# A change to a kernel

A Trainium2 kernel in Tile. Each change is traced through the code before it is run; then its result is given, and at the end why.

## The inputs

From the reference program:

~~~python
D_MODEL = 1024
BATCH = 1
SEQ = 512
DEPTH = 1
N_META = 16
D_FF = 2816
RET_HEADS = 4
RET_DK = 256
RET_DV = 512
RET_CHUNK = 128
ATT_HEADS = 8
ATT_DH = 128
IDX_HEADS = 8
IDX_DH = 64
TOPK_MAX = 256
DSA_QBLOCK = 32
ROPE_THETA = 10000.0
EPS = 1e-6
RET_QK = RET_HEADS * RET_DK
RET_V = RET_HEADS * RET_DV
ATT_W = ATT_HEADS * ATT_DH
IDX_Q = IDX_HEADS * IDX_DH
IN_SPLITS = (RET_QK, RET_QK, RET_V, RET_V, ATT_W, ATT_W, ATT_W, IDX_Q, IDX_DH, IDX_HEADS, D_MODEL, D_MODEL)
D_IN = sum(IN_SPLITS)
kernel_name = 'hybrid_retention_dsa_macaron'
_drawn_inputs = setup_inputs
def setup_inputs(seed: int = 0) -> dict:
    key = jax.random.key(seed)
    ks = jax.random.split(key, 16)
    f32 = jnp.float32
    def dense(k, fan_in, fan_out):
        return jax.random.normal(k, (DEPTH, fan_in, fan_out), f32) * fan_in ** -0.5
    def gain(k, shape):
        return 1.0 + 0.02 * jax.random.normal(k, shape, f32)
    return {
        'x': jax.random.normal(ks[0], (BATCH, SEQ, D_MODEL), f32),
        'meta_tokens': jax.random.normal(ks[1], (N_META, D_MODEL), f32),
        'ffn1_norm': gain(ks[2], (DEPTH, D_MODEL)),
        'ffn1_w_gate': dense(ks[3], D_MODEL, D_FF),
        'ffn1_w_up': dense(ks[4], D_MODEL, D_FF),
        'ffn1_w_down': dense(ks[5], D_FF, D_MODEL),
        'mix_norm': gain(ks[6], (DEPTH, D_MODEL)),
        'w_in': dense(ks[7], D_MODEL, D_IN),
        'w_ret_out': dense(ks[8], RET_V, D_MODEL),
        'w_att_out': dense(ks[9], ATT_W, D_MODEL),
        'w_mix_out': dense(ks[10], D_MODEL, D_MODEL),
        'ffn2_norm': gain(ks[11], (DEPTH, D_MODEL)),
        'ffn2_w_gate': dense(ks[12], D_MODEL, D_FF),
        'ffn2_w_up': dense(ks[13], D_MODEL, D_FF),
        'ffn2_w_down': dense(ks[14], D_FF, D_MODEL),
        'final_norm': gain(ks[15], (D_MODEL,)),
    }
def setup_inputs(seed=0):
    import zlib
    import numpy as np
    out = dict(_drawn_inputs(seed))
    spreads = {}
    factors = {'ffn1_norm': 5.001, 'mix_norm': 3.563, 'ffn2_norm': 7.467, 'final_norm': 2.86}
    for name, (base, spread) in spreads.items():
        noise = np.random.default_rng([zlib.crc32(name.encode()), seed]).standard_normal(out[name].shape)
        drawn = base * np.exp(spread * noise) if base else spread * noise
        out[name] = __import__('jax').numpy.asarray(drawn.astype(out[name].dtype))
    for name, factor in factors.items():
        out[name] = (out[name] * factor).astype(out[name].dtype)
    return out
~~~

## The kernel

This version passes the check below. Parts that the changes do not touch are left out, as marked.

~~~python
import math
from contextlib import ExitStack
import numpy as np
import concourse.bass as bass
import concourse.tile as tile
from concourse import mybir
from concourse.masks import make_identity
from concourse._compat import with_exitstack
F32 = mybir.dt.float32
F32R = mybir.dt.float32r
AF = mybir.ActivationFunctionType
ALU = mybir.AluOpType
PSUM = bass.MemoryType.PSUM
DRAM = bass.MemoryType.DRAM
P = 128
D = 1024
KD = D // P
S = 512
# ... lines 19 to 68 left out
def kernel_body(ctx: ExitStack, tc: tile.TileContext, x, meta, g1, wg1, wu1, wd1, gm,
# ... lines 70 to 77 left out
    def pool(name, bufs=1, space=None, side=None):
# ... lines 79 to 82 left out
    cpool = ctx.enter_context(tc.tile_pool(name="cpool", bufs=1))
# ... lines 84 to 92 left out
    mhalf = cpool.tile([P, 5], F32, name="mhalf")
    nc.gpsimd.memset(mhalf, -0.5)
# ... lines 95 to 184 left out
    def rstd_of(col, n, dim, dst, sp, psum, tail):
        nb = -(-n // P)
        ms = sp.tile([P, 5], F32, tag="ms", name="ms", bufs=2)
        nc.vector.tensor_scalar(ms[:, :nb], col[:, :nb], 1.0 / dim, EPS, ALU.mult, ALU.add)
        r = sp.tile([P, 5], F32, tag="rcol", name="rcol", bufs=2)
        nc.gpsimd.tensor_tensor(r[:, :nb], ms[:, :nb], mhalf[:, :nb], ALU.pow)
# ... lines 191 to 201 left out
        for c0 in range(0, n, S):
            cs = slice(c0, min(c0 + S, n))
            for i, part in enumerate((hi, lo)):
                nc.tensor.matmul(ps[:, cs], ones_r, part[:, cs], start=i == 0, stop=i == 1)
# ... lines 206 to 286 left out
    class Sevens:
# ... lines 288 to 293 left out
        def room(self, name):
# ... lines 295 to 334 left out
        def add_t(self, n, a, b):
            self.ts[n] = self.room(("g", "st")[n % 2 == 0])
# ... lines 337 to 407 left out
        def pair_steps(self, f, soon):
            d, th = {}, self.th
            def take_gate(i, ps, other):
                if i == 0:
                    d["g"], d["st"] = self.room("g"), self.room("st")
# ... lines 413 to 421 left out
            def take_up(i, ps, other):
                if i == 0:
                    d["u"] = self.room("g")
# ... lines 425 to 453 left out
    if True:
# ... lines 455 to 551 left out
        with tc.manual_schedule(engines={mybir.EngineType.PE, mybir.EngineType.Activation, mybir.EngineType.DVE}):
            pss = [pair_tile("psg"), pair_tile("psg")]
            keep_busy(10)
            nc.scalar.activation(junk[:, :4], mhalf[:, :4], AF.Square)
# ... lines 556 to 650 left out
        with tc.manual_schedule(engines=BUSY):
# ... lines 652 to 654 left out
            part = halves(psus[1])[0]
            mm3(part[:1], w1, xs, KD)
# ... lines 657 to 659 left out
            mm3(part[1:], w1, xs, KD)
# ... lines 661 to 880 left out
        def enter_mixer():
# ... lines 882 to 887 left out
            tp["make"] = lambda: room("tmp")[:, :T]
            dv["norm"] = rstd_steps(late["s"], T, D, late["R"], fp, lambda: mm_tile("psn"))
            dv["q"], dv["s"] = (place(t) for t in ("s2", "s1"))
        def room(name):
            return dv["pool"].tile([P, 1024], F32, tag="rm", name=name, bufs=4)
# ... lines 893 to 921 left out
        def add_ts(n, a, b):
            ts[n] = room("ts").rearrange("p (k t) -> p k t", k=4)
# ... lines 924 to 998 left out
        def rope_ops(at, cols):
            a, b = (p[0].bitcast(F32) for p in at)
            cs, sn = (t[:, cols] for t in tables)
            t1, t2 = (room("rope")[:, : cols.stop - cols.start] for _ in range(2))
# ... lines 1003 to 1019 left out
        class Values:
# ... lines 1021 to 1054 left out
            def last_tokens(self):
# ... lines 1056 to 1062 left out
                r = room("rest")[:, : 4 * P]
# ... lines 1064 to 1070 left out
            def steps(self, nxt, beside):
# ... lines 1072 to 1074 left out
                def step(i):
# ... lines 1076 to 1080 left out
                    def run(w, lower):
# ... lines 1082 to 1097 left out
                        if i in (1, 5, 7):
                            d[i] = room("part")
# ... lines 1100 to 1111 left out
                        if i == 13:
                            r = room("part")
# ... lines 1114 to 1121 left out
        def gate_step(c0, i):
# ... lines 1123 to 1125 left out
            def run(w, lower):
# ... lines 1127 to 1129 left out
                t = room("gate")[:, :S]
# ... lines 1131 to 1252 left out
    def place_tails(i):
        for r, part in ((0, 0), (32, 0), (64, 1)):
            nc.gpsimd.dma_start(tp["v"][r : r + NM].bitcast(F32).rearrange("q (c d) -> q c d", c=4),
                                vd[i, part].rearrange("(c q) d -> q c d", q=32)[:NM])
# ... lines 1257 to 1324 left out
    if True:
        TT = nc.vector.tensor_tensor
        heads = [dict(t=[], sg=[], o=[]) for _ in range(RH)]
# ... lines 1328 to 1434 left out
        def weighted(ps, vb, prob):
            for kb in range(4):
                vh, vl = (part[:, kb * P : (kb + 1) * P] for part in vb[:2])
# ... lines 1438 to 1441 left out
        def weigh(h, c):
# ... lines 1443 to 1451 left out
            TT(t, ps, d["sg"][c], ALU.mult)
# ... lines 1453 to 1457 left out
        def silu(h, ps):
            sg = rt.tile([P, S], F32, tag="sg", name="sg", bufs=4)
            nc.scalar.activation(sg, ps, AF.Silu)
            heads[h]["sg"].append(sg)
        def norm_sums(h):
# ... lines 1463 to 1466 left out
            ms = rt.tile([P, 5], F32, tag="ms", name="ms", bufs=2)
            nc.vector.tensor_scalar(ms[:, :4], col[:, :4], 1.0 / DV, EPS, ALU.mult, ALU.add)
            r = d["rcol"] = rt.tile([P, 5], F32, tag="rcol", name="rcol", bufs=2)
            nc.gpsimd.tensor_tensor(r[:, :4], ms[:, :4], mhalf[:, :4], ALU.pow)
# ... lines 1471 to 1477 left out
        def norm_all(h):
            d = heads[h]
            ps = sm_tile("psn")
            for i, part in enumerate(d["diag"]):
                nc.tensor.matmul(ps, ones_r, part, start=i == 0, stop=i == 1)
# ... lines 1483 to 1676 left out
        def keep_gate(ps):
            t = rt.tile([P, S], F32, tag="sg", name="gate", bufs=4)
# ... lines 1679 to 1807 left out
    def out_tile_goes_on(w, ps, k):
        mm3([(ps, slice(0, S))], [part[:, k:] for part in w], lambda _: ao_parts[k], 1, False, True, True)
# ... lines 1810 to 2023 left out
                    lower()
                    lower()
                    pending.insert(0, taken)
                fetch(h)
                if h == 1:
                    values_raw(5)
                if h == 2:
                    values_parts(5)
                if h == 4:
                    place_tails(5)
            def out_step(i, w, lower):
                if i == 2:
                    out_ = weigh_v(AH - 1)
                    for a in psats:
                        out_tile_goes_on(*a, KD - 2)
                    out_()()
                    for a in psats:
                        out_tile_goes_on(*a, KD - 1)
                    ps = sm_tile("psat")
                    mm3([(ps, slice(0, S))], w, lambda k: ao_parts[k], KD)
                    psats.append((w, ps))
                    return
                catch_up()
                ps = sm_tile("psat") if i else mm_tile("psat")[:, :S]
                mm3([(ps, slice(0, S))], w, lambda k: ao_parts[k], KD - 2, onto=True)
                psats.append((w, ps))
                if i == 0:
                    lower()
                    lower()
                for low in come_back(((0, 1), (2, 3))[i]):
                    low()
            at_step.update({"first": first_step, "query": query_step, "key": key_step, "gate": gate_step_,
                            "scored gate": scored_gate, "weighed gate": weighed_gate, "out": out_step})
            vs = []
            place_tails(4)
            with tc.manual_schedule(engines=BUSY):
                for _ in pipe:
                    pass
        mo_cols, mo_first = Cols(w_mo, 0, KD), []
        mgs = ExitStack()
        mgp = mgs.enter_context(pool("mgp", 1, side="right"))
        mg = []
        with pool("ou") as ou:
            tp.update(pool=ou, bufs=3)
            for c in range(2):
                t = ou.tile([P, S], F32, tag="gate", name="gate", bufs=1)
                nc.scalar.dma_start(t, gd[c])
                gate_acc(c, t)
            for c in range(KD):
                if c < len(psats):
                    ps = psats[c][1]
                else:
                    raw_pinned[:] = [True]
                    w = ao_cols.next()
                    ps = sm_tile("psat")
                    mm3([(ps, slice(0, S))], w, lambda k: ao_parts[k], KD)
                    if c == KD - 1:
                        mo_first += [mo_cols.next() for _ in range(2)]
                t = ou.tile([P, S], F32, tag="sa", name="sa", bufs=3)
                nc.scalar.dma_start(t, gd[KD + c])
                nc.vector.scalar_tensor_tensor(t, t, 1.0, ps, ALU.add, ALU.mult)
                if c in doubled:
                    nc.vector.tensor_tensor(t, t, acc_r[c], ALU.add)
                else:
                    nc.vector.scalar_tensor_tensor(t, t, 0.5, acc_r[c], ALU.mult, ALU.add)
                mh = mgp.tile([P, S], F32R, tag=f"mh{c}", name="mh")
                ml = mgp.tile([P, S], F32R, tag=f"ml{c}", name="ml")
                if c in doubled:
                    nc.scalar.activation(mh, t, AF.Copy, scale=0.5)
                    nc.vector.scalar_tensor_tensor(ml, t, 0.5, mh.bitcast(F32), ALU.mult, ALU.subtract)
                else:
                    split(t, mh, ml)
                mg.append((mh, ml))
    rtabs.close()
    f1s.close()
    units_on = ExitStack()
    f2w = units_on.enter_context(pool("f2w"))
    f2 = {}
    ssum3 = block_room("R")
    def pair_of(tag):
# ... lines 2104 to 2111 stand in the diff
        return lambda: pool_order(lo, src, accum_op=ALU.add)
    def parts(v, odd=False, how=in_two):
        if odd:
            hi, lo = (f2["odd"].tile([P, 2, S], F32R, tag=t, name=t, bufs=2) for t in ("dhi", "dlo"))
        else:
            hi, lo = (wpool.tile([P, 1024 + WPAD], F32R, tag=t, name=t, bufs=3)[:, :1024].rearrange("p (k c) -> p k c", k=2)
                      for t in ("whi", "wlo"))
        return hi, lo, how(v, hi, lo)
    def by_token(v):
        return v.rearrange("p (q x) -> p q x", x=32)
    class Unit:
        PRODUCTS = [("11", "B11", "X"), ("12", "B21", "Z"), ("s2", "T2", "X"), ("s1", "T1", "Y"),
                    ("21", "T3", "X"), ("12", "B22", "Y"), ("22", "T4", "X")]
        LOADS = {4: (("11", 0),), 5: (("21", 0),), 6: (("11", 2),), 7: (("22", 0), ("12", 0)), 8: (("21", 2),),
                 10: (("12", 2),), 11: (("22", 2),)}
        SUMS = {1: ((1, 2),), 2: ((3, 0),), 4: ((4, 0),), 5: ((3, 2),), 7: ((4, 2),)}
        FIRST_SUMS = {1: ((1, 2),), 3: ((3, 0),), 5: ((4, 0), (3, 2)), 7: ((4, 2),)}
        SPLITS = {0: ((2, 1), (4, 1)), 1: ((2, 0),), 2: ((1, 0), (1, 1)), 4: ((3, 0), (3, 1)), 7: ((4, 0),)}
        def __init__(self, u, prev):
            self.u, self.prev, self.q, self.d = u, prev, {}, {}
        def source(self, n, j):
            r0 = (int(n[1]) - 1) * 4 * P + j * P
            w = (wg2, wu2)[int(n[0]) - 1]
            return w[r0 : r0 + 2 * P, self.u * S : (self.u + 1) * S].rearrange("(k p) c -> p k c", p=P)
        def load(self, n, j, how=nc.sync.dma_start):
            if (n, j) not in self.q:
                self.q[n, j] = self.room(n, j)
            how(self.q[n, j], self.source(n, j))
        def room(self, n, j):
            if self.u in (1, 3) and (n, j) in (("12", 0), ("21", 0)):
                return f2["extra"][:, int(n[0]) - 1]
            return pair_of(f"w{n}{j}")
        def added_load(self, j):
            t = self.q["s1", j] = pair_of(f"s1{j}")
            in_order(t, self.source("21", j))
            pool_order(t, self.source("22", j), accum_op=ALU.add)
        def sums(self, n, j):
            q, TT = self.q, nc.vector.tensor_tensor
            if n == 0:
                q["s1", j] = pair_of(f"s1{j}")
                TT(q["s1", j], q["21", j], q["22", j], ALU.add)
            elif n == 1:
                q["s2", j] = pair_of(f"s2{j}")
                TT(q["s2", j], q["s1", j], q["11", j], ALU.subtract)
            elif n == 3:
                TT(q["21", j], q["11", j], q["21", j], ALU.subtract)
            else:
                TT(q["12", j], q["12", j], q["s2", j], ALU.subtract)
        def tokens(self, name, k, t):
            ts = slice(t * P, (t + 1) * P)
            if name[0] == "T":
                return [p[:, int(name[1]) - 1, k, ts] for p in f2["tt"]]
            k, t = k + 4 * (name[1] == "2"), t + 2 * (name[2] == "2")
            return [p[:, t * P : (t + 1) * P] for p in xs(k)]
        def is_far(self, i):
            return i % 2 == 0 and (self.u > 0 or i in (6, 8, 10))
        def ahead(self, i):
            if not self.is_far(i):
                return 3
            return 5 if self.u else 4
        def upper(self, i):
            v = self.q[self.PRODUCTS[i // 2][0], i % 2 * 2]
            return parts(v, i % 2 == 1 and (self.u > 0 or i > 1), (in_two, in_two_by_pool)[self.is_far(i)])
        def run(self, i, w, lower):
            d = self.d
            _, name, bank_ = self.PRODUCTS[i // 2]
            j, onto = i % 2 * 2, i // 2 in (2, 4, 5, 6)
            if i in (0, 2, 6):
                d[bank_] = mm2(f"psv{bank_}").rearrange("p (t c) -> p t c", t=2)
            for n, which in enumerate(((0, 1), (2,)) if self.is_far(i) else ((0, 1, 2),)):
                for t in range(2):
                    for k in range(2):
                        xh, xl = self.tokens(name, j + k, t)
                        for m in which:
                            a, b = ((xh, w[0]), (xl, w[0]), (xh, w[1]))[m]
                            nc.tensor.matmul(d[bank_][:, t], a, b[:, k, :], start=not onto and j + k + m == 0,
                                             stop=j + k == 3 and m == 2, skip_group_check=onto)
                    if n == 0 and t == 0:
                        lower()
            self.behind(i)
# ... lines 2192 to 2198 stand in the diff
                    TT(d[frm], d[bank_], d[frm], ALU.add)
                if i == at + 1 and at != 9:
                    self.silu(d[frm], 2 * (at == 11))
            if i == 13:
                self.scale(1, d[7], d[5])
            if p:
                p.finish(i)
            else:
                if i == 0:
                    token_sums(KD - 1)
# ... lines 2209 to 2215 stand in the diff
                                             AF.Copy)
                if i == 3:
                    norm_column()
                if i == 6:
                    self.load("22", 0)
                    self.load("22", 2)
            for n, j in (self.SUMS if p else self.FIRST_SUMS).get(i, ()):
                if p and n == 1:
                    self.sums(0, j)
                self.sums(n, j)
            nxt = self.next
            if nxt:
                for n, j in self.LOADS.get(i, ()):
                    nxt.load(n, j)
                if i in (11, 12):
                    nxt.sums(i - 11, 0)
            else:
                for g in {4: (0,), 6: (1,), 7: (2, 3)}.get(i, ()):
                    load_last(g)
        def silu(self, t, b0):
            for b in range(2):
                nc.scalar.activation(t[:, b], t[:, b], AF.Silu, scale=f2["r"][:, b0 + b : b0 + b + 1])
        def new_h(self):
            self.d["H"] = f2["room"].tile([P, 4, 512], F32, tag="H", name="H")
        def scale(self, half, up, sg):
            if "H" not in self.d:
                self.new_h()
            out = self.d["H"][:, 2 * half : 2 * half + 2, :].rearrange("p w (q b x) -> p (w q) b x", b=2, x=32)
            for b in range(2):
                r = f2["r"][:, 2 * half + b : 2 * half + b + 1]
# ... lines 2246 to 2252 stand in the diff
        def leave(self, n):
            z = self.d["z", n]
            for a in range(4):
                pool_order(hx[self.u, 2 * n : 2 * n + 2].rearrange("o k (m x) (a r) -> a x (o k m) r", x=32, a=4)[a],
                           z[32 * a : 32 * a + 32].rearrange("x o (q r) -> x (o q) r", r=64))
        def finish(self, i):
            H, sub = self.d.get("H"), lambda *a: nc.vector.tensor_tensor(*a, ALU.subtract)
            if i == 0:
                self.scale(0, self.d["X"], self.d[1])
            elif i == 6 and self.u:
                sub(H[:, 0::2], H[:, 2:4], H[:, 0::2])
            elif i == 7 and self.u:
                sub(H[:, 3], H[:, 3], H[:, 0])
                sub(H[:, 1], H[:, 1], H[:, 3])
            for n, (turned, left) in enumerate(((3, 4), (5, 6), (8, 10), (9, 12))[: 4 if self.u else 2]):
                if i == turned:
                    self.turn(n)
                if i == left:
                    self.leave(n)
    units = []
    for u in range(5):
        units.append(Unit(u, units[-1] if u else None))
    for a, b in zip(units, units[1:] + [None]):
        a.next = b
    glast = {}
    def load_last(g):
        t = glast[g] = pair_of(("w110", "w112", "s10", "s12")[g])
        for i, w in enumerate((wg2, wu2)):
            nc.sync.dma_start(t[:, :, i * 2 * P : (i + 1) * 2 * P],
                              w[2 * g * P : (2 * g + 2) * P, F1 * P :].rearrange("(k p) c -> p k c", p=P))
    def last_run(g, w, lower):
        if g == 0:
            glast["ps"] = [mm2("psl") for _ in range(2)]
        for b in range(4):
            ps = glast["ps"][b // 2][:, b % 2 * S : (b % 2 + 1) * S]
            for k in range(2):
                xh, xl = (t[:, b * P : (b + 1) * P] for t in xs(2 * g + k))
                for i, (x_, m) in enumerate(((xh, w[0]), (xl, w[0]), (xh, w[1]))):
                    nc.tensor.matmul(ps, x_, m[:, k, :], start=g + k + i == 0, stop=g == 3 and k == 1 and i == 2)
            if b == 0:
                lower()
# ... lines 2294 to 2300 stand in the diff
    def last_scale():
        H = glast["H"] = f2["room"].tile([P, 4, 512], F32, tag="H", name="H")
        for b in range(4):
            up = glast["ps"][b // 2][:, b % 2 * S + 2 * P : (b % 2 + 1) * S]
            half = b // 2
            out = H[:, half, :].rearrange("p (q b x) -> p q b x", b=2, x=32)[:, :, b % 2, :]
# ... lines 2307 to 2313 stand in the diff
        for a in range(4):
            nc.gpsimd.dma_start(hg.rearrange("o (m x) (a r) -> a x (o m) r", x=32, a=4)[a],
                                glast["z"][32 * a : 32 * a + 32].rearrange("x o (q r) -> x (o q) r", r=64))
    xq = {}
    def split_token_sum(n, i):
        t = xq[n in (2, 4), i]
        part = t[:, :, 2 * P :] if n in (2, 3) else t[:, :, : 2 * P]
        split(part, *(p[:, n - 1, 2 * i : 2 * i + 2, :] for p in f2["tt"]))
    def token_sums(c):
        TT, one, two = nc.vector.tensor_tensor, slice(0, 2 * P), slice(2 * P, S)
        i = c // 2 % 2
        a = xq[False, i]
        if c < 4:
            TT(a[:, :, one], a[:, :, two], a[:, :, one], ALU.subtract)
            return
        b = xq[True, i]
        TT(a[:, :, two], b[:, :, two], a[:, :, two], ALU.subtract)
        TT(b[:, :, two], b[:, :, two], a[:, :, one], ALU.subtract)
        TT(b[:, :, one], b[:, :, one], b[:, :, two], ALU.subtract)
    def norm_column():
        col = mm2("psn")
        for b in range(4):
# ... lines 2336 to 2343 stand in the diff
        steps_ += [(lambda g=g: parts(glast[g]), lambda *a, g=g: last_run(g, *a), 2 + (g < 3)) for g in range(4)]
        ws, begin = {}, {}
        for i, (upper, _, ahead_) in enumerate(steps_):
            begin.setdefault(i - ahead_, []).append(i)
        for i in range(3):
            ws[i] = steps_[i][0]()
            yield
            ws[i][2]()
            yield
        for i, (_, run, _) in enumerate(steps_):
            now = begin.get(i, ())
            for j in now:
                ws[j] = steps_[j][0]()
            run(ws.pop(i)[:2], lambda: [ws[j][2]() for j in now])
            yield
    unit_pipe = run_units()
    with pool("om") as ou:
        tp.update(pool=ou, bufs=3)
        def to_squares(c, hc):
            if c % 4 == 0:
# ... lines 2364 to 2369 stand in the diff
                                        squares[c // 4][32 * a : 32 * a + 32].rearrange("x m c y -> x m (c y)"))
        squares = []
        late_sums = block_sums(range(EARLY_SUMS, 8), lambda: [block_room(t) for t in ("R", "ssum2", "caus", "score3")],
                               nc.gpsimd.dma_start)
        cols = mo_cols
        EARLY = {2: (("11", 0), ("11", 2)), 3: (("s1", 0),), 4: (("12", 0), ("s1", 2)), 5: (("12", 2), ("21", 0)), 6: (("21", 2),)}
        one, two = slice(0, 2 * P), slice(2 * P, S)
        firsts, hcs = [pair_of(t) for t in ("s20", "s22")], []
        for j in (0, 2):
            units[0].q["11", j] = pair_of(f"w11{j}")
        def mixed(c):
            w = mo_first.pop(0)
            if c == 4:
                firsts.append(pair_of("s20"))
            for i in {0: range(4), 4: (4, 5), 5: (6, 7)}.get(c, ()):
                hcs.append(firsts[i // 2][:, i % 2] if i < 6 else ou.tile([P, S], F32, tag="hc", name="hc", bufs=2))
                in_order(hcs[i], hd[i])
            hc = hcs[c]
            ps = sm_tile("psmo")
            mm3([(ps, slice(0, S))], w, lambda k: mg[k], KD)
            if c < KD - 2:
                mo_first.append(cols.next())
            if c < 6:
                next(late_sums, None)
            for n, j in EARLY.get(c, ()):
                if n == "s1":
                    units[0].added_load(j)
                else:
                    units[0].load(n, j, in_order)
            if c >= 5:
                next(unit_pipe)
                next(unit_pipe)
            nc.vector.tensor_tensor(hc, ps, hc, ALU.add)
            h, l = new_x(c)
            if c % 2 == 0:
                xq[c > 3, c // 2 % 2] = pair_of(("w220", "w222", "w220", "s22")[c // 2])
            xc = xq[c > 3, c // 2 % 2][:, c % 2, :]
            for t in (one, two):
# ... lines 2408 to 2416 stand in the diff
                units[0].sums(1, 0)
        with tc.manual_schedule(engines=BUSY):
            for c in range(KD):
                mixed(c)
    raw_pinned.clear()
    raw_room.clear()
    mgs.close()
    accs.close()
    sel.close()
    mixps.close()
    with ExitStack() as later, ExitStack() as sides, ExitStack() as tts:
        mms = ExitStack()
# ... lines 2429 to 2434 stand in the diff
                                for name in ("z", "extra"))
        ttp2 = tts.enter_context(pool("tt2", 1, side="right"))
        f2["tt"] = [ttp2.tile([P, 4, 4, 2 * P], F32R, tag=f"t{c}", name=f"t{c}") for c in "hl"]
        hid, pb, hTok = {}, {}, []
        def bank2(name):
            return pb["pool"].tile([P, S], F32, tag="bank", name=name)
        def read_hidden(f):
            two, k = f % 4 // 2, f % 2
            src = hx[0, 2 * two : 2 * two + 2, k] if f < F0 else hg[2 * (f - F1) : 2 * (f - F1) + 2]
            hid[f, "raw"] = f2["hid"].tile([P, S], F32, tag="hraw", name="hraw", bufs=3)
            in_order(hid[f, "raw"].rearrange("p (h r) -> p h r", h=2), src.rearrange("h p r -> p h r"))
        def split_hidden(f):
            hid[f] = tuple(f2["hid"].tile([P, S], F32R, tag=f"h{c}{f}", name=f"h{c}") for c in "hl")
            return in_two(hid[f, "raw"], *hid[f])
        tokens = {}
        def read_tokens(i):
            t = tokens[i] = block_room(("R", "R", "ssum2")[i % 3])
            in_order(t, ht[i // 4, i % 4 * P : (i % 4 + 1) * P].rearrange("t a q -> t (a q)"))
        def take_tokens(i):
            cs = slice(i // 4 * S, (i // 4 + 1) * S)
            nc.scalar.activation(hTok[i % 4][:, cs].rearrange("p (c a y) -> p c a y", c=4, a=4),
                                 tokens[i].rearrange("p (a c y) -> p c a y", a=4, c=4), AF.Copy)
        def add_sums(b, cs, ps):
            nc.vector.scalar_tensor_tensor(hTok[b][:, cs], ps, 0.5, hTok[b][:, cs], ALU.mult, ALU.add)
        def products(ps, b, k, w, j, first, last, onto=False):
            h, l = hid[k]
            bs = slice(b * P, (b + 1) * P)
            for i, (a, m) in enumerate(((h, w[0]), (h, w[1]), (l, w[0]))):
                nc.tensor.matmul(ps, a[:, bs], m[:, j, :], start=first and i == 0, stop=last and i == 2,
                                 skip_group_check=onto)
        def down(f0, nf, n, taken_by):
            d = {}
            steps = []
            for at in range(n):
                c, k0 = divmod(at * 2, nf)
                def pre(at=at, c=c, k0=k0):
                    if at % 2 == 0:
                        d["raw"] = wpool.tile([P, 2048], F32, tag="raw", name="raw", bufs=2).rearrange("p (k c) -> p k c", k=4)
                    d[at] = d["raw"][:, at % 2 * 2 : at % 2 * 2 + 2]
                    rows = slice((f0 + k0) * P, (f0 + k0 + 2) * P)
                    in_order(d[at], wd2[rows, c * S : (c + 1) * S].rearrange("(k p) c -> p k c", p=P))
                def run(w, lower, c=c, k0=k0):
                    if k0 == 0 and "pool" in pb:
                        d["ps"] = [bank2("psd") for _ in range(4)]
                    elif k0 == 0:
                        d["ps"] = [t[:, i * S : (i + 1) * S] for t in [mm2("psd") for _ in range(2)] for i in range(2)]
                    for b in range(4):
                        for k in range(k0, k0 + 2):
                            products(d["ps"][b], b, f0 + k, w, k - k0, k == 0, k == nf - 1)
                        if b == 1:
                            lower()
                            if todo:
                                todo.pop(0)()
                    if k0 == nf - 2:
                        for b in range(4):
                            add_sums(b, slice(c * S, (c + 1) * S), d["ps"][b])
                            taken_by(b, c)
                steps.append((pre, lambda at=at: d[at], run))
            return steps, d
        todo = []
        def keep(b, c):
            pass
        fin = {}
        def square_sum(b, i, cs):
            junk = fin["p"].tile([P, 512], F32, tag="junk", name="junk", bufs=2)
            nc.scalar.activation(junk[:, : cs.stop - cs.start], hTok[b][:, cs], AF.Square,
                                 accum_out=fin["sums"][:, b, i : i + 1])
        def mean(b, i, last):
            at = fin["sums"][:, b, i : i + 1]
            nc.vector.tensor_scalar(at, at, 1.0 / D, fin["sums"][:, b, i - 1 : i] if i else EPS, ALU.mult, ALU.add)
            if last:
                r = fin["p"].tile([P, 1], F32, tag="fr", name="fr", bufs=4)
                nc.gpsimd.tensor_tensor(r, at, mhalf[:, 0:1], ALU.pow)
                return r
        def mean_square(b, i, cs):
            h, at = hTok[b][:, cs], fin["sums"]
            junk = fin["p"].tile([P, 512], F32, tag="junk", name="junk", bufs=2)
            nc.vector.tensor_tensor_reduce(junk[:, : cs.stop - cs.start], h, h, 1.0 / D, at[:, b, i - 1 : i],
                                           ALU.mult, ALU.add, at[:, b, i : i + 1])
        def root(b, i):
            r = fin["p"].tile([P, 1], F32, tag="fr", name="fr", bufs=4)
            nc.gpsimd.tensor_tensor(r, fin["sums"][:, b, i : i + 1], mhalf[:, 0:1], ALU.pow)
# ... lines 2517 to 2610 left out
        held = []
        steps += last[:2] + [(*t[:2], lambda w, lower: held.append(w)) for t in last[2:]]
        pipe = steps_through([t[:3] for t in steps], ahead)
        with tc.manual_schedule(engines=BUSY):
# ... lines 2615 to 2618 left out
            f2["hid"] = hids2.enter_context(pool("hid2", 1, side="right"))
# ... lines 2620 to 2641 left out
            fp = fin["p"] = later.enter_context(pool("f2", 1))
# ... lines 2643 to 2683 left out
            for part, cs in zip(parts, quarters):
                for d, w in ends:
                    half_product(part, d, w, 1, w is held[0], w is held[1], False, cs)
# ... lines 2687 to 2690 left out
            for i, (part, at) in enumerate(zip(parts, ats)):
                add_sums(1, at, part)
# ... lines 2693 to 2728 left out
~~~

## The check

Each version is built for the chip and then run in the instruction-level simulator with its race detector on. The run must end, and the outputs must be finite and agree with the reference within bounds. A version can fail by a data race, a semaphore race, a deadlock, NaN or inf, wrong values, a read of memory that it has not written, or a refusal by the build. The simulator fills memory that was never written with NaN and refuses most reads of bytes that still belong to an earlier tile. Tile gives a tile its slot at its first write; tiles of one tag take their slots in the order in which the code first writes them, while other ready work may be reordered; a deadlock over slots is found when the kernel is built.

## Change 1, to the kernel above

~~~diff
--- before.py
+++ after.py
@@ -2104,8 +2104,8 @@
         return f2w.tile([P, 2, S], F32, tag=tag, name=tag, bufs=1 + (tag == "w220"))
     def mm2(name):
         return f2["mm"].tile([P, 1024], F32, tag="mm", name=name)
-    def room2(name):
-        return f2["room"].tile([P, 2, S], F32, tag="rm", name=name, bufs=3)
+    def room2(i, name):
+        return f2["room"].tile([P, 2, S], F32, tag=f"rm{i}", name=name)
     def in_two_by_pool(src, hi, lo):
         nc.scalar.activation(hi, src, AF.Copy)
         nc.scalar.activation(lo, src, AF.Copy, scale=-1.0)
@@ -2192,7 +2192,7 @@
         def behind(self, i):
             d, p, TT = self.d, self.prev, nc.vector.tensor_tensor
             if i in (1, 5, 7):
-                d[i] = room2("part")
+                d[i] = room2({1: 0, 5: 2, 7: 1}[i], "part")
                 nc.scalar.activation(d[i], d[{1: "X", 5: "X", 7: "Y"}[i]], AF.Copy)
             for at, frm, bank_ in ((3, 1, "Z"), (9, 7, "X"), (11, 5, "Y")):
                 if i == at:
@@ -2209,7 +2209,7 @@
                 for n, at in self.SPLITS.get(i, ()):
                     split_token_sum(n, at)
                 if i == 1:
-                    f2["ss"] = room2("ss")[:, :, : 2 * P]
+                    f2["ss"] = room2(1, "ss")[:, :, : 2 * P]
                     for t in range(2):
                         nc.scalar.activation(f2["ss"][:, t].rearrange("p (b a y) -> p a b y", b=2, a=4),
                                              ssum3[:, t * 2 * P : (t + 1) * 2 * P].rearrange("p (a b y) -> p a b y", b=2, a=4),
@@ -2246,7 +2246,7 @@
                 nc.vector.scalar_tensor_tensor(out[:, :, b, :], by_token(up[:, b]), r, by_token(sg[:, b]),
                                                ALU.mult, ALU.mult)
         def turn(self, n):
-            z = self.d["z", n] = f2["z"][:, n % 2] if self.u < 4 else room2("z")
+            z = self.d["z", n] = f2["z"][:, n % 2] if self.u < 4 else room2((2, 0, 1, 2)[n], "z")
             for u in range(2):
                 v = n % 2 * 2 + u
                 nc.vector.transpose(z[:, u], self.d["H"][:, v % 2 * 2 + v // 2])
@@ -2294,7 +2294,7 @@
         for n in ((0, 3, 4, 5), (6, 7), (8, 9), (10, 12))[g]:
             units[4].finish(n)
     def last_silu():
-        glast["sg"] = room2("sg").rearrange("p a c -> p (a c)").rearrange("p (b c) -> p b c", b=4)
+        glast["sg"] = room2(0, "sg").rearrange("p a c -> p (a c)").rearrange("p (b c) -> p b c", b=4)
         for b in range(4):
             nc.scalar.activation(glast["sg"][:, b], glast["ps"][b // 2][:, b % 2 * S : b % 2 * S + 2 * P], AF.Silu,
                                  scale=f2["r"][:, b : b + 1])
@@ -2307,7 +2307,7 @@
             nc.vector.scalar_tensor_tensor(out, by_token(up), f2["r"][:, b : b + 1], by_token(glast["sg"][:, b]),
                                            ALU.mult, ALU.mult)
     def last_turn():
-        z = glast["z"] = room2("zl").rearrange("p a c -> p (a c)").rearrange("p (o c) -> p o c", o=4)
+        z = glast["z"] = room2(1, "zl").rearrange("p a c -> p (a c)").rearrange("p (o c) -> p o c", o=4)
         for u in range(4):
             nc.vector.transpose(z[:, u], glast["H"][:, u % 2, u // 2 * 2 * P : (u // 2 + 1) * 2 * P])
     def last_leave():
@@ -2336,8 +2336,7 @@
             nc.tensor.matmul(col[:, b : b + 1], f2["ss"][:, b // 2, b % 2 * P : (b % 2 + 1) * P], ones, start=True, stop=True)
         ms = f2w.tile([P, 4], F32, tag="ms", name="ms")
         nc.vector.tensor_scalar(ms, col[:, :4], 1.0 / D, EPS, ALU.mult, ALU.add)
-        r = f2["r"] = f2["room"].tile([P, 4], F32, tag="r", name="r")
-        nc.gpsimd.tensor_tensor(r, ms, mhalf[:, :4], ALU.pow)
+        nc.gpsimd.tensor_tensor(f2["r"], ms, mhalf[:, :4], ALU.pow)
     def run_units():
         steps_ = [(lambda un=un, i=i: un.upper(i), lambda *a, un=un, i=i: un.run(i, *a), un.ahead(i))
                   for un in units for i in range(14)]
@@ -2364,6 +2363,7 @@
                 own = acc_pool[0].tile([P, 4, S], F32, tag=f"accr{c // 4}", name="squares")
                 squares.append(own.rearrange("p k t -> p (k t)").rearrange("p (m c y) -> p m c y", m=16, c=4))
             nc.vector.transpose(squares[c // 4][:, :, c % 4, :], hc)
+        def squares_go(c):
             if c % 4 == 3:
                 for a in range(4):
                     nc.gpsimd.dma_start(ht[c // 4].rearrange("(m x) a q -> a x m q", x=32)[a],
@@ -2408,9 +2408,10 @@
                 nc.scalar.activation(xc[:, t].rearrange("p (b a y) -> p a b y", b=2, a=4),
                                      hc[:, t].rearrange("p (a b y) -> p a b y", b=2, a=4), AF.Identity,
                                      scale=gains[:, 2, c : c + 1])
+            to_squares(c, hc)
             split(xc, h[:, :S], l[:, :S])
             add_square(hc, ssum3, c == 0, ou, S)
-            to_squares(c, hc)
+            squares_go(c)
             if c in (1, 3, 5):
                 token_sums(c)
             if c == 6:
@@ -2429,6 +2430,8 @@
         f2["mm"] = mms.enter_context(pool("f2mm", 4, PSUM))
         mm_done = mms.close
         f2["room"] = sides.enter_context(pool("f2r", 1, side="right"))
+        f2["r"] = f2["room"].tile([P, 4], F32, tag="r", name="r")
+        room2(2, "part")
         units[0].new_h()
         f2["odd"] = tts.enter_context(pool("f2d", 1, side="right"))
         f2["z"], f2["extra"] = (wpool.tile([P, 2048], F32, tag="raw", name=name, bufs=2).rearrange("p (a k c) -> p a k c", a=2, k=2)
~~~

### Trace

1. The diff, in order.
   - `room2` takes an index. Tag `rm` with three slots becomes tags `rm0`, `rm1`, `rm2` with one slot each, `[P, 2, S]` F32.
   - `behind` maps i=1 to `rm0`, i=5 to `rm2` and i=7 to `rm1`.
   - `f2["ss"]` goes to `rm1`.
   - `turn` in unit 4 maps n=0..3 to `rm2, rm0, rm1, rm2`.
   - `last_silu` goes to `rm0`, and `last_turn` to `rm1`.
   - `norm_column` writes `f2["r"]` instead of making it.
   - `to_squares` loses its DMA part to `squares_go`, and the transpose now comes before `split` and `add_square`.
   - At setup, `f2["r"]` is made, and `room2(2, "part")` is called with its result dropped.

2. Space. The old tag reserved 3 × 4096 = 12288 bytes per partition. The three new tags reserve 4096 each, again 12288. `r` was already in `f2["room"]` under the same tag. The pool's total stays put, so only the order of tags inside it may differ. Pools opened afterwards on the right (`f2d`, `tt2`) see the same size.

3. Does the dropped tile from `room2(2, "part")` hold the only slot of `rm2`? Nothing writes or reads it. A tile takes its slot at its first write, so this one never takes one, and it has no accessor for a release to wait on. The next tile of `rm2` is `d[5]` of unit 0, first written by `nc.scalar.activation(d[i], ...)` at i=5. It finds the slot free. The call can only fix the place of the tag in the pool.

4. `f2["r"]` made early. Its writer is `nc.gpsimd.tensor_tensor(f2["r"], ms, mhalf[:, :4], ALU.pow)`, in SBUF with SBUF inputs, legal for that engine as before. The first reader is `silu`, at `i == at + 1` with at=3, so i=4 of unit 0. `norm_column()` runs at i=3 of unit 0. Could a run step start before the setup line? `mixed` calls `next(unit_pipe)` twice for c=5, 6, 7, six yields in all. The three prologue steps of `run_units` use exactly six. The first `run` therefore comes after the `om` block, where `f2["r"]` exists. The write stands before the read.

5. Unit 0 through the new tags.
   - i=1: `d[1]` in `rm0`, copied from X, then `ss` in `rm1`.
   - i=3: `TT(d[frm], d[bank_], d[frm], ALU.add)` updates `rm0`. `norm_column` reads `ss` in its matmuls, the last printed use of `ss`.
   - i=4: silu on `rm0`.
   - i=5: `d[5]` in `rm2`, free.
   - i=7: `d[7]` in `rm1`. The earlier holder `ss` was last read at i=3, four steps back in every engine's order, so the ScalarE write waits only on matmuls already issued.
   - i=9 adds into `rm1`, i=11 adds into `rm2`, and i=12 runs silu on `rm2`.
   - i=13: `self.scale(1, d[7], d[5])` reads `rm1` and `rm2` for the last time.

6. Unit 1, standing for the middle ones. At i=0 `p.finish(0)` runs `self.scale(0, self.d["X"], self.d[1])`, the last read of unit 0's `rm0`. At i=1 the new `d[1]` is first written in `rm0`, one step later. At i=5 `rm2` was released at the previous i=13, and at i=7 `rm1` likewise. `turn` for units 0 to 3 uses `f2["z"]`, so nothing else enters these tags. Is any step asked to write a tag whose old tile is read later in the code? None in units 1 to 4. Per step at most one new tile per tag is wanted.

7. Unit 4's tail, run by `last_run` through `for n in ((0, 3, 4, 5), (6, 7), (8, 9), (10, 12))[g]`.
   - g=0: `finish(0)` reads `d[1]` in `rm0`. `finish(3)` is `turn(0)` into `rm2`, whose `d[5]` ended at i=13. `finish(4)` leaves z0. `finish(5)` is `turn(1)` into `rm0`, just freed by `finish(0)` on the same engine, VectorE.
   - g=1: `finish(6)` leaves z1 from `rm0`.
   - g=2: `finish(8)` is `turn(2)` into `rm1`, whose `d[7]` ended at i=13. `finish(9)` is `turn(3)` into `rm2`, after the DMAs of `leave(0)`.
   - g=3: 10 leaves z2, and 12 leaves z3.

   The wait of `turn(3)` is on DMAs issued two groups earlier. For their data those need only the transposes of `turn(0)`, so likely no cycle forms.

8. The last group. `last_silu` takes `rm0`, whose z1 left at 6. `last_turn` takes `rm1`, whose z2 left at 10. The lines that call these two are left out. The old order of the tiles was z0, z1, z2, z3, sg, zl over three slots, where sg had to wait on one of z1, z2 and z3, and zl on another. With both `leave` calls in the g=3 list, the new pairing asks for z1 and z2, the two oldest. The data forces `last_scale` to follow the `sg` write and `last_turn` to follow `last_scale`. The new H in `last_scale` also needs `turn(3)` done, which comes at g=2.

9. Shapes. `room2` still returns `[P, 2, S]`. Slicing `[:, :, : 2 * P]` gives `[P, 2, 256]`. The two rearranges to `[P, 4, 256]` are untouched. Every printed call has an index in 0..2: the dictionary covers 1, 5, 7 and the tuple covers n=0..3. All printed callers carry two arguments.

10. The moved transpose. `nc.vector.tensor_tensor(hc, ps, hc, ALU.add)` produces `hc`, then `new_x` and the activations into `xc` read it, and now `nc.vector.transpose(squares[c // 4][:, :, c % 4, :], hc)` comes straight after. Does `split` or `add_square` change `hc`? `split(xc, h, l)` writes h and l. The body of `add_square` is left out. However, the transposed data reaches `hTok` through `ht`, where `add_sums` adds the FFN output to it, so the old late transpose already needed the unsquared values. An `add_square` that overwrote `hc` would have broken the passing version. The same bytes are transposed.

11. The target `own` has tag `accr0` at c=0 and `accr1` at c=4. The printed readers of `acc_r` lie in the preceding `ou` loop, before any `mixed(c)`. An earlier first write therefore meets only finished or ordered readers. `squares_go` runs at c=3 and c=7, after four transposes, and its DMA reads `squares[c // 4]`, so the data dependency follows the tile. Its place after `add_square` is where it stood, which leaves the DMA order on GpSimd alone. VectorE meets the transpose with only `hc` and the slot to wait for, nothing that hangs on the later split.

12. Weighing. The riskiest new access is `turn(3)` of unit 4 writing `rm2` over z0, with the dropped `rm2` tile beside it. The first closes on `leave(0)` at `finish(4)`, and the second on the slot being given at first write. The left-out calls of `last_silu` and `last_turn` leave a small rest. No printed line leads to a fault, and the forecast is that the version passes.

Verdict before the run: it passes the check (chance of passing: 90 in 100).

### Result

The version passed the check.

## Why change 1 passed

A near version deadlocked:

~~~text
DeadlockException: Deadlock detected!
Tile w122_12293 (needed by I-12294, InstDMACopy from kernel.py::2139) is waiting for a slot of tag 'w122' (without tag= or offset=, a tile's tag is its name) of pool 'f2w' (bufs=1); all of that tag's slots are held by w122_11907.
Tile w110_12459 (needed by I-12460, InstDMACopy from kernel.py::2139) is waiting for a slot of tag 'w110' (without tag= or offset=, a tile's tag is its name) of pool 'f2w' (bufs=1); all of that tag's slots are held by w110_12170.
Tile part_12229 (needed by I-12230, InstActivation from kernel.py::2196) is waiting for a slot of tag 'rm0' of pool 'f2r' (bufs=1); all of that tag's slots are held by part_12086.
[cut]
~~~

From that version to this one:

~~~diff
--- before.py
+++ after.py
@@ -2193,5 +2193,5 @@
             d, p, TT = self.d, self.prev, nc.vector.tensor_tensor
             if i in (1, 5, 7):
-                d[i] = room2(i // 2 % 3, "part")
+                d[i] = room2({1: 0, 5: 2, 7: 1}[i], "part")
                 nc.scalar.activation(d[i], d[{1: "X", 5: "X", 7: "Y"}[i]], AF.Copy)
             for at, frm, bank_ in ((3, 1, "Z"), (9, 7, "X"), (11, 5, "Y")):
~~~

The place that could break most easily is the single slot now behind each of the three tags. Rule, from the code and the message: with one slot per tag, the old tile's last reader must not wait, through data or through an engine's fixed order, for the new tile's first write.

In this version `{1: 0, 5: 2, 7: 1}[i]` keeps the three parts of a unit apart. `d[1]` is read last by `self.scale(0, self.d["X"], self.d[1])` in `finish(0)`, which runs at i=0 of the next unit. That is after `d[5]` and `d[7]` are written, and one step before the next `d[1]`. `d[7]` in `rm1` follows `ss`, last read at i=3. `d[5]` and `d[7]` end at i=13 in `self.scale(1, d[7], d[5])`.

The near version used `i // 2 % 3`, which gives 0 for i=1, 2 for i=5 and 0 for i=7. There `d[7]` needed `rm0` while `d[1]` of the same unit still held it until the next unit. The message shows `part_12229` waiting for `rm0`, held by `part_12086`: likely `d[7]` and `d[1]` of one unit. The waits on `w122` and `w110` are likely consequences of that stall.

On a chip. No chip run of this version is shown, and a pass in the simulator leaves that open.

The trace in hindsight. The forecast was right. Steps 5 and 6 decided it: they give each part its own tag and put the last read of `rm0` at i=0 of the next unit, one step before its new tile. One clause is unsupported: step 10 says that `new_x` reads `hc`, but the printed call is `new_x(c)`, without `hc`, and its body is left out. Nothing in the forecast rests on that clause. Recounted: 3 × 4096 = 12288 bytes, and three prologue steps of two yields against six `next` calls. Step 8 rested on the unseen calls of `last_silu` and `last_turn`, and step 10 inferred the left-out body of `add_square`. The pass settles for the build and simulator that the tail finds its slots and that the transposed values stay right.

To carry over. When a rotating tag is split into tags of one slot each, list for every new tag the tiles in order of first write and check that each one's last read, including reads made during the next unit's steps, comes before the next tile's first write.
